# A change to a kernel

A Trainium2 kernel in raw Bass. Each change is traced through the code before it is run; then its result is given, and at the end why.

## The inputs

From the reference program:

~~~python
D_MODEL = 1024
BATCH = 1
SEQ = 512
DEPTH = 1
MEM_LEN = 256
HD = 64
SB_HEADS = 8
FOX_HEADS = 8
MEM_HEADS = 4
MEM_HD = 128
D_SB = SB_HEADS * HD
D_FOX = FOX_HEADS * HD
D_MEM = MEM_HEADS * MEM_HD
N_BRANCH = 3
D_FF = 4 * D_MODEL
BLOCK_Q = 128
EPS = 1e-6
NEG_INF = -1e30
SPLITS = (D_SB, D_SB, D_SB, D_FOX, D_FOX, D_FOX, FOX_HEADS, D_MEM, N_BRANCH * D_MODEL)
D_IN = sum(SPLITS)
CHUNK = 64
A_HEADS = 8
A_DK = 128
A_DV = 128
A_QK = A_HEADS * A_DK
A_VW = A_HEADS * A_DV
CONV_K = 4
A_CONV_CH = 2 * A_QK + A_VW
B_HEADS = 16
B_DH = 64
B_W = B_HEADS * B_DH
BAND_CHUNKS = 8
BAND_LEN = (BAND_CHUNKS + 1) * CHUNK
MAX_REL = 256
N_REL = (CHUNK - 1) + MAX_REL + 1
M_HEADS = 4
M_DH = D_MODEL // M_HEADS
D_FF_2 = ((8 * D_MODEL + 3 * 256 - 1) // (3 * 256)) * 256
IN_SPLITS = (A_QK, A_QK, A_VW, A_VW, A_HEADS, A_HEADS, B_W, B_W, B_W, D_MODEL, D_MODEL)
N_IN = sum(IN_SPLITS)
_drawn_inputs = setup_inputs
def setup_inputs(seed=0):
    out = dict(first_inputs(seed))
    for name, value in second_inputs(seed + 1).items():
        if name != "x":
            out[name + "_2"] = value
    return out
def setup_inputs(seed=0):
    import zlib
    import numpy as np
    out = dict(_drawn_inputs(seed))
    spreads = {}
    factors = {'g_mix_norm': 5.003,
     'g_mem_norm': 8.0,
     'g_fox_q': 8.0,
     'g_fox_k': 8.0,
     'g_mem_q': 8.0,
     'g_mem_k': 8.0,
     'g_mlp_norm': 3.028,
     'norm_mix_2': 7.69,
     'head_norm_2': 8.0,
     'rel_bias_2': 3.099,
     'norm_xattn_2': 8.0,
     'norm_mem_2': 8.0,
     'norm_ffn_2': 19.347,
     'norm_final_2': 8.059}
    for name, (base, spread) in spreads.items():
        noise = np.random.default_rng([zlib.crc32(name.encode()), seed]).standard_normal(out[name].shape)
        drawn = base * np.exp(spread * noise) if base else spread * noise
        out[name] = __import__('jax').numpy.asarray(drawn.astype(out[name].dtype))
    for name, factor in factors.items():
        out[name] = (out[name] * factor).astype(out[name].dtype)
    return out
~~~

## The kernel

This version passes the check below. Parts that the changes do not touch are left out, as marked.

~~~python
from collections import Counter
from contextlib import ExitStack
from dataclasses import dataclass, field
from itertools import islice, repeat
import concourse.bass as bass
from concourse import mybir
F32 = mybir.dt.float32
F32R = mybir.dt.float32r
I32 = mybir.dt.int32
BF16 = mybir.dt.bfloat16
ACT = mybir.ActivationFunctionType
ALU = mybir.AluOpType
AX = mybir.AxisListType
T = 512
D = 1024
# ... lines 16 to 32 left out
CB = {"ident": (0, 128), "strict": (128, 128), "causal": (256, 128), "incl": (384, 128), "chunk": (512, 128)}
NCB = 640
# ... lines 35 to 67 left out
def constants():
# ... lines 69 to 87 left out
    cb = np.zeros((128, NCB), np.float32)
    cb[:, 0:128] = r == c
    cb[:, 128:256] = np.where(r >= c, NEG, 0.0)
    cb[:, 256:384] = np.where(c > r, NEG, 0.0)
    cb[:, 384:512] = np.where(c >= r, 0.0, NEG)
    cb[:, 512:640] = np.where(c > r, 0.0, NEG)
    return cf, cb
@dataclass(eq=False)
class Use:
    place: str
    freed: list
    bank: int = -1
    before: list = field(default_factory=list)
@dataclass(eq=False)
class Gemm:
    name: str
    col: int
    ks: list
    src: str
    ev: str
    a: dict
    use: Use
    n: int = T
    uses: list = field(default_factory=list)
    blocks: dict = field(default_factory=dict)
# ... lines 113 to 119 stand in the diff
        "sm_p": "mp_p xa_p", "sm_t": "mp_t xa_t", "o_hi": "m_hi", "o_lo": "m_lo", "r_ln": "nr_ln", "r": "nr",
        "pe_rms": "pe_nrms"}
SEM = {event: name for name, events in SAME.items() for event in events.split()}
class Hand:
    def __init__(self, k, engine):
        self.k, self.engine, self.tail, self.waited = k, engine, None, {}
    def up(self, name, *keys, by=1):
        sem = SEM.get(name, name)
        n = self.k.count[sem] = self.k.count[sem] + by
        for key in keys:
            self.k.values[name, key] = n
        self.tail = name, n
        return self.k.sem(sem), by
    def fresh(self, name, key):
        n, name = 1 if self.k.first else self.k.values[name, key], SEM.get(name, name)
        if self.waited.get(name, 0) >= n:
            return False
        self.waited[name] = n
        return True
class Kernel:
    def __init__(self, nc, ctx, dram, values, tails):
        self.nc, self.ctx, self.dram, self.values, self.tails = nc, ctx, dram, values, tails
        self.count, self.sems, self.open = Counter(), {}, []
        self.first = not values
        bank = lambda i, n=1: ctx.enter_context(nc.psum_tensor(f"bank{i}", [128, n * T], F32))
# ... lines 145 to 155 left out
    def at(self, name, key):
        return self.sem(name), 1 if self.first else self.values[name, key]
# ... lines 158 to 170 left out
    def cb(self, name):
        o, w = CB[name]
        return self.cbt[:, o:o + w]
    def sb(self, name, shape, dt=F32):
        cm = self.nc.sbuf_tensor(name, shape, dt)
        self.open.append(cm)
        return cm.__enter__()
# ... lines 178 to 181 left out
        sb, two = self.sb, range(2)
# ... lines 183 to 214 left out
        sb, half = self.sb, T // 2
# ... lines 216 to 218 left out
    def allocate_block1(self):
        sb, two = self.sb, range(2)
        flat = lambda t: t[:].rearrange("p a b -> p (a b)")
# ... lines 222 to 239 left out
        self.sbh = [flat(o)[:, 0:1280] for o in self.ofx]
# ... lines 241 to 247 left out
        self.fxst = [sb(f"fxst{i}", [128, 4]) for i in two]
        self.fxzb = [sb(f"fxzb{i}", [128, T]) for i in two]
        self.mmst = sb("mmst", [128, 8])
        self.close(m1)
        self.mg1 = sb("mgh", [128, 8, T], F32R), sb("mgl", [128, 8, T], F32R)
        self.b1buf = [self.q[1][:], self.k[1][:], flat(self.v[0]), flat(self.v[1]), flat(self.mk)[:, 0:T], flat(self.mk)[:, T:]]
        self.close(m2)
    def allocate_block2(self):
        sb, two = self.sb, range(2)
        self.ya = sb("ya", [128, 8, T])
        m1 = len(self.open)
        self.oa = sb("oah", [128, 8, T], F32R), sb("oal", [128, 8, T], F32R)
        self.onr2 = sb("onr2", [128, 128], F32R)
        self.cx = [sb(f"cx{i}", [128, T + 3]) for i in two]
        self.q2 = [sb(f"gq2{i}", [128, T]) for i in range(3)]
        self.g3 = [{n: sb(f"g{n}{i}", [128, T]) for n in "qkv"} for i in two]
        self.gz = [sb(f"gz_{i}", [128, T]) for i in range(3)]
        self.gcell = [{n: sb(f"c{n}{i}", [128, T]) for n in ("qd", "kd", "u", "wt")} for i in two]
        for i, c in enumerate(self.gcell):
            c["s"], c["eg"] = sb(f"cs{i}", [128, 128]), sb(f"ceg{i}", [128, 4])
            c["uu"] = [sb(f"cuu{i}{f}", [128, 128]) for f in two]
            c["pt"] = sb(f"cpt{i}", [128, T])
        self.gbc, self.factors = sb("gbc", [128, 2 * T]), sb("gfac", [128, 5, 256])
# ... lines 271 to 276 stand in the diff
        self.close(m1)
        self.ob = sb("obh", [128, 8, T], F32R), sb("obl", [128, 8, T], F32R)
        self.bgate = [sb(f"bgate{i}", [128, T]) for i in range(6)]
        m3 = len(self.open)
        self.bq, self.bk = [sb(f"bq{i}", [128, T]) for i in two], [sb(f"bk{i}", [128, T]) for i in two]
        self.bv, self.bvT = [sb(f"bv{i}", [128, 4, 128]) for i in two], sb("bvT", [128, T])
        self.band = [sb(f"band{i}", [128, T]) for i in range(4)]
        self.bd = {n: [sb(f"bd{n}{i}", [128, w]) for i in two] for n, w in (("p", T), ("pt", T), ("st", 4), ("zb", T))}
        self.close(m3)
        self.mg2 = sb("mg2h", [128, 8, T], F32R), sb("mg2l", [128, 8, T], F32R)
        self.b2buf = [sb(f"b2g{i}", [128, T])[:] for i in range(6)]
        self.memx2 = sb("memx2", [128, 8, NM])
    def allocate_xattn(self):
        sb, two = self.sb, range(2)
        self.mk2, self.mv2 = sb("mk2", [128, 8, NM]), sb("mv2", [128, 2, 1024])
        self.o3 = sb("o3h", [128, 8, T], F32R), sb("o3l", [128, 8, T], F32R)
        self.mh2 = sb("mhh2", [128, 8, NM], F32R), sb("mhl2", [128, 8, NM], F32R)
        self.raw2 = [sb(f"mraw2{i}", [128, NM]) for i in two]
        self.xq = [sb(f"xq{i}", [128, T]) for i in range(6)]
        self.xa = {n: [sb(f"xa{n}{i}", [128, w]) for i in two] for n, w in (("p", T), ("pt", T), ("st", 4))}
        self.nm2 = sb("nm2r", [128, NM]), sb("nm2acc", [128, NM]), [sb(f"nm2tmp{i}", [128, NM]) for i in two]
def st(kind, what, *uses):
    return kind, what, uses
# ... lines 300 to 341 left out
class Norm:
# ... lines 343 to 346 left out
    scale: float
# ... lines 348 to 377 left out
class Schedule:
# ... lines 379 to 402 left out
    def proj(self, name, col, out, place, ph, scale=1.0, bank="gemm"):
        key = (name, col, 0)
        return self.gemm(name, col, range(8), ("H", ph), "h", place, [("dve_ev", key)], out=out, scale=scale, bank=bank)
# ... lines 406 to 409 left out
    def norm(self, no, out, u_out, raw, raw_ref, ones, scale, gain, n=T, bank="b7", split=None):
        k = self.k
        sq, r = k.sqb[0][:, 0:n], k.sqb[1][:, 0:n]
        o = Norm(no, out, raw, ones, scale, gain, n, raw_ref, sq, r, Use("sqb0", [("hn_lo", no) if split else ("pe_hn", no)]),
# ... lines 414 to 420 left out
    def halved_norm(self, no, out, u_out, raw, raw_ref, ones, scale, gain):
        k = self.k
        o = Norm(no, out, raw, k.onr[ones][:], scale, gain, T, raw_ref, k.sqb[0][:], k.sqb[1][:], Use("sqb0", [("hn_lo", no)]),
# ... lines 424 to 435 left out
    def values(self, name, col, ph, vT, place_vT, out, u_out, bank="gemm"):
# ... lines 437 to 449 left out
    def first(self):
        k = self.k
        q, kk = (self.proj("w_in", c, b[0][:], Use(n, self.done2("sb", 0)), "mix", scale=s, bank=p)
# ... lines 453 to 470 left out
    def seven(self, no, name, cols, ev, ph, a):
        n = self.nseven = self.nseven + 1
        bank = [2, 5][n % 2]
        u = {"X": Use(f"b{bank}", [("sv_21", no)]), "V": Use(f"b{bank + 1}", [("sv_11", no)]), "Y": Use(f"b{bank + 2}", [("sv_12", no)]),
             "p0": Use("sv_p0", [("sv_11", no)]), "p1": Use("sv_p1", [("sv_22", no)]), "p2": Use("sv_p2", [("sv_12", no)])}
# ... lines 476 to 485 left out
        at = PLACES[ev == "up"]
# ... lines 487 to 560 left out
    def sb_proj(self, p):
        k, s = self.k, p % 2
        d = self.done2("sb", p)
        return [(self.proj("w_in", 128 * p, k.q[s][:], Use(f"q{s}", d), "mix", scale=0.125), None),
                (self.proj("w_in", 512 + 128 * p, k.k[s][:], Use(f"k{s}", d), "mix"), None),
                self.values("w_in", 1024 + 128 * p, "mix", k.vT, "vT", k.v[s], Use(f"v{s}", d))]
    def normed(self, no, out, u_out, s, col, ones, scale, gain):
        k = self.k
        r, key = k.qr[s][:], ("w_in", col, 0)
        return (self.proj("w_in", col, r, Use(f"qr{s}", [("hn_out", no)]), "mix"),
                self.halved_norm(no, out, u_out, r, ("dve_ev", key), ones, scale, gain))
# ... lines 572 to 578 left out
    def fox_forget(self, key):
# ... lines 580 to 584 left out
        u = Use("spare", [("ff_row", 0)])
        fb = [Use(f"fb{h}", [("sm_mx", (("fox", h // 2, h % 2), 3))]) for h in range(4)]
        yield [st("ff_row", u, u)] + [st("fox_rows", (h, fb[h]), fb[h]) for h in range(4)]
# ... lines 588 to 599 left out
        use = Use("b6", [(n, (src, p, x)) for n in ("o_hi", "o_lo") for x in range(2)])
# ... lines 601 to 625 left out
    def gated(self, tag, ph, gates, branches, bufs, pre, late=False):
# ... lines 627 to 629 left out
        for m in range(4 if tag == "a2" else 0, 8):
            A = bufs[2 + m % 2]
            uA = Use(f"cu{m % 2}" if tag == "a2" else f"{tag}acc{m % 2}", [("gt_copy", m)] if tag == "a2" else [("sp_hi", (mg, m)), ("sp_lo", (mg, m))])
            for j, ((gname, gcol), (bname, src, nk)) in enumerate(zip(gates, branches)):
                gkey, bkey = (gname, gcol + 128 * m, 0), (bname, 128 * m, 0)
# ... lines 635 to 637 left out
                if (m, j) not in pre:
                    yield from self.gate(gname, gcol + 128 * m, s, Use(f"{tag}s{n % 2}", [("dve_ev", bkey)]), ph)
# ... lines 640 to 658 left out
    def block1(self):
# ... lines 660 to 687 left out
        gcol = (3592, 4616, 5640)
        pre, early = {}, (("q0", k.q[0]), ("k0", k.k[0]), ("vT", k.vT), ("qr0", k.qr[0]), ("qr1", k.qr[1]))
        def pre_gates():
            for n, (place, b) in enumerate(early):
                m, j = divmod(n, 3)
                pre[m, j] = b[:], place
                yield self.proj("w_in", gcol[j] + 128 * m, b[:], Use(place, []), "mix"), None
# ... lines 695 to 705 left out
        yield from self.gated("b1", "mix", [("w_in", c) for c in gcol],
# ... lines 707 to 720 left out
                                       uses=[Use(f"f1t{(t + x) % 4}", [("sp_hi", ("u1", t + x)), ("sp_lo", ("u1", t + x))])]) for x in range(2))
                        yield from self.seven(("up", t), name, (col, col + 128), "up", "mlp", a)
                    continue
                g = self.gemm(name, col, range(8), ("H", "mlp"), "up", Use(f"f1t{t % 4}", [("sp_hi", ("u1", t)), ("sp_lo", ("u1", t))]),
                              [("dve_ev", (name, col, 0))], b=k.f1t[t % 4], t=t, free=free)
                if c == 0:
                    yield from islice(g, 1)
                    yield [st("sv_q", ("mlp", m // 2)) if m % 2 == 0 else st("sv_t", ("mlp", m // 2))]
                yield from self.after_seven(g, m % 2 and SEVEN[0][4 * c + (m + 1) // 2:][:m < 7] == "7")
            yield from self.after_seven(self.residual("w_ff_down", "u1", range(8 * c, 8 * c + 8), "mix2" if c == 3 else None, "norm_mix_2",
                                                      ("w_ff_up", 4096 - 128, 0)))
        yield [st("fence", "gdn")]
    def gdn_scalars(self):
        u = Use("b5", [("gs_be", 0)])
        yield from repeat([], 3)
        yield [st("gs_in", u, u)]
        yield from repeat([], 5)
        u = Use("b7", [("gs_er", 0)])
        yield [st("gs_cols", u, u)]
        ub, ub2 = Use("b7", [("gs_row", 0)]), Use("b6", [("gs_row", 1)])
        rows = Use("gbc", self.gbc_freed(0))
        yield [st("gs_rows", (ub, ub2), ub, ub2)]
# ... lines 743 to 749 stand in the diff
            us = []
            yield [st("sig", (items, us)), st("tables", None)]
            if items[0][0] == "v":
                yield [st("mark", ("silu", items[0][1]))]
        def later(g):
            return silus(("v", g, k.g3[g % 2]["v"], ("conv", ("v", g))), ("z", g, k.gz[g % 3], ("dve_ev", ("w_in_2", 3072 + 128 * g, 0))))
        if h == 8:
            return [], later(7)
        work = []
        for n in "kqv":
            j, x = "qkv".index(n), CX[n]
            work.append((self.proj("w_in_2", 128 * (8 * j + h), k.cx[x][:, 3:3 + T], Use(f"cx{x}", [("conv", (n, h))]), "mix2"), None))
        work.append((self.proj("w_in_2", 3072 + 128 * h, k.gz[h % 3][:], Use(f"gz{h % 3}", [("gs_oz", h)]), "mix2"), None))
        freed = {"q": [("pe_qk", h), ("gp_qd", h), ("gq2", h)], "k": [("pe_ktr", h)], "v": [("pe_vtr", h)]}
        def conv(n):
            yield [st("need", ("w_in_2", 128 * (8 * "qkv".index(n) + h), 0))]
            u = Use(f"g{n}{s}", freed[n])
            yield [st("conv", (n, h, 0, u), u)]
            for x in range(1, 4):
                yield [st("conv", (n, h, x, None))]
        def unit(n, g):
            b = k.g3[s][n][:]
# ... lines 772 to 785 left out
    def gdn_prep(self, h):
# ... lines 787 to 790 left out
        side = [[st("gp_eg", (h, u), U("eg", "gRk", ("gp_egc", h), ("gp_qd", h))), self.decay(h, "incl", ("gp_pt", h))],
# ... lines 792 to 795 left out
        if h < 7:
            r = Use("gbc", self.gbc_freed(h + 1))
# ... lines 798 to 805 left out
        tail = [self.sub(h + 1), self.decay(h + 1, "chunk", ("gp_lt", h + 1))] if h < 7 else []
# ... lines 807 to 811 left out
    def decay(self, h, mask, freed):
        u = Use("gD", [freed])
        return st("decay", (h, mask, u), u)
# ... lines 815 to 842 left out
    def block2(self):
# ... lines 844 to 854 left out
        yield [st("none", None, *(Use(n, [("st_rows", 0)]) for n in ("gD", "gL")))]
        yield [self.sub(0), self.decay(0, "chunk", ("gp_lt", 0))]
# ... lines 857 to 867 left out
        def proj(p):
            s, d = p % 2, self.done2("band", p)
            return [self.values("w_in_2", 6160 + 128 * p, "mix2", k.bvT, "bvT", k.bv[s], Use(f"bv{s}", d)),
                    (self.proj("w_in_2", 4112 + 128 * p, k.bq[s][:], Use(f"bq{s}", d), "mix2", scale=0.125), None),
# ... lines 872 to 1043 left out
def tensor_program(k, pe):
    hand = Hand(k, "pe")
    at, up, fresh = k.at, hand.up, hand.fresh
    bank = [b[:] for b in k.banks]
# ... lines 1048 to 1056 left out
    def wait(*refs):
        for ref in refs:
            if fresh(*ref):
                pe.wait_ge(*at(*ref))
# ... lines 1061 to 1101 left out
        for use in w.uses if x == 0 else ():
# ... lines 1103 to 1119 left out
    def seven(p, i):
        use = p.uses["XYXVXYX"[i]]
        if i in (0, 1, 3):
            free(use)
        elif i == 2:
            pe.wait_ge(*at("sv_p0", p.no))
        elif i == 4:
            pe.wait_ge(*at("sv_p2", p.no))
        elif i == 5:
            pe.wait_ge(*at("sv_p1", p.no))
# ... lines 1130 to 1132 left out
        for j in range(UNIT):
# ... lines 1134 to 1138 left out
            else:
                n = {1: 0, 2: 1, 4: 2, 6: 3}[i]
                hi, lo = seven["th"][:, 4 * n + j, :], seven["tl"][:, 4 * n + j, :]
                hi_ref, lo_ref = ("sv_th", (p.ph, j, n)), ("sv_tl", (p.ph, j, n))
# ... lines 1143 to 1202 left out
    def sb_scores(two):
        p = two[0].i
        s2 = p % 2
        wait(("dve_ev", ("w_in", 128 * p, 0)), ("dve_ev", ("w_in", 512 + 128 * p, 0)), ("cb", 0), ("ld_cg", 0))
# ... lines 1207 to 1213 left out
        for o in two:
            for s in (0, 1, 3, 2):
                i = mm(sb_regions(o)[s][:, 0:128], k.cb("ident"), k.cb("strict"), False, False)
# ... lines 1217 to 1249 left out
    def soft_scores(two, b):
# ... lines 1251 to 1263 left out
        if fox:
            for o in two:
                i = mm(bank[2 + o.hh][:, 128 * b:n], k.cb("ident"), k.cb("causal"), False, True)
# ... lines 1267 to 1451 left out
        for use in uses:
# ... lines 1453 to 1459 left out
    for kind, a in k.order:
# ... lines 1461 to 1496 left out
        elif kind == "ff_row":
# ... lines 1498 to 1532 left out
def scalar_program(k, act):
    hand = Hand(k, "act")
    at, up, fresh = k.at, hand.up, hand.fresh
    bank = [b[:] for b in k.banks]
# ... lines 1537 to 1540 left out
    def wait(*refs):
        for ref in refs:
            if fresh(*ref):
                act.wait_ge(*at(*ref))
    def tables():
        act.preload_act_table_set("natural_log_exp_and_others")
    def split_hi(u):
# ... lines 1548 to 1554 left out
        act.activation(k.whi[u % NSPLIT][:], k.source(u), ACT.Copy).then_inc(*up("whi", u))
# ... lines 1556 to 1566 left out
    def first_h(i):
        act.wait_ge(*at("ld_x%d" % i, 0))
        act.activation(k.hh[:, i, :], k.x[:, i, :], ACT.Copy, scale=k.vec("g_mix_norm", i)).then_inc(*up("h_hi", ("mix", i)))
    def next_h(ph, i, gain, src_ref, h_free, uses):
        src = k.x[:, i, :]
        act.wait_ge(*at(*src_ref))
        if gain:
            if h_free:
                wait(("pe_w", h_free))
            act.activation(k.hh[:, i, :], src, ACT.Copy, scale=k.vec(gain, i)).then_inc(*up("h_hi", (ph, i)))
# ... lines 1577 to 1579 left out
        if ph == "fin":
            act.activation(k.fout[:, i, :], src, ACT.Copy, scale=k.vec("norm_final_2", i)).then_inc(*up("fin", i))
# ... lines 1582 to 1585 left out
    def rsqrt(out, ssq, scale, name, key, done, done_key, eps=None):
        act.activation(out, ssq, ACT.Ln, scale=scale, bias=k.eps[:, 0:1] if eps is None else eps).then_inc(*up(name, key))
        act.wait_ge(*at(name, key))
        act.activation(out, out, ACT.Exp, scale=-0.5).then_inc(*up(done, done_key))
    R_FREE = {"mlp": ("w_in", 5640 + 896, 0), "mix2": ("w_ff_up", 4096 - 128, 0), "x2": ("w_in_2", 8208 + 896, 0),
              "ffn": ("w_mq_2", 896, 0), "fin": ("w_gate_up_2", 2816 + 128 * 21, 0)}
    def rms(ph, use):
# ... lines 1593 to 1597 left out
        rsqrt(k.R[:], bank[7], 1.0 / D, "r_ln", ph, "r", ph)
    def half_rms(c0, use):
# ... lines 1600 to 1603 left out
        rsqrt(k.R[:, half], bank[use.bank][:, half], 1.0 / D, "r_ln", ("fin", c0), "r", ("fin", c0))
    def mem_rms(w, use):
        act.wait_ge(*at("pe_nrms", w))
        rsqrt((k.nm1, k.nm2)[w - 1][0][:], bank[use.bank][:, 0:NM], 1.0 / D, "nr_ln", w, "nr", w)
    def mem_hi(w, i):
        tmp, hi = (k.nm1, k.nm2)[w - 1][2][i % 2], (k.mh1, k.mh2)[w - 1][0]
        act.wait_ge(*at("nout", (w, i)))
        act.activation(hi[:, i, :], tmp[:], ACT.Copy).then_inc(*up("sp_hi", (("mem", w), i)))
# ... lines 1612 to 1615 left out
    def norm_split(o, use):
        free(use)
        act.wait_ge(*at(*(o.summed or ("hn_sq", o.no))))
        act.activation(o.split[0], o.sq, ACT.Copy).then_inc(*up("hn_hi", o.no))
    def norm_rsqrt(o):
        free(o.u_r)
        act.wait_ge(*at("pe_hn", o.no))
        rsqrt(o.r, bank[o.u_bank.bank][:, 0:o.n], o.scale, "hn_ln", o.no, "hn_r", o.no, o.eps)
    def turn(o):
# ... lines 1625 to 1628 left out
        act.activation(o.out, src, ACT.Copy).then_inc(*up("act_turn", o.no))
    def evict(g, place):
        a, o = g.a, bank[g.use.bank][:, 0:g.n]
        if g.ev == "copy":
# ... lines 1633 to 1635 left out
            act.activation(a["out"], o, ACT.Copy).then_inc(*up("act_ev", g.key))
# ... lines 1637 to 1641 left out
        elif g.ev == "half":
# ... lines 1643 to 1647 left out
            act.activation(k.fout[:, 7, half], k.x[:, 7, half], ACT.Copy, scale=k.vec("norm_final_2", 7)).then_inc(*up("fin", (7, a["c0"])))
        elif g.ev == "up":
# ... lines 1650 to 1652 left out
            act.activation(a["b"][:], a["b"][:], ACT.Square).then_inc(*up("up_sq", a["t"]))
            act.wait_ge(*at("up_sq", a["t"]))
            act.activation(k.u1[0][:, a["t"] % 16, :], a["b"][:], ACT.Copy).then_inc(*up("sp_hi", ("u1", a["t"])))
# ... lines 1656 to 1659 left out
        elif g.ev == "times":
# ... lines 1661 to 1663 left out
            act.activation(k.u2[0][:, a["t"] % 16, :], a["s"][:], ACT.Copy).then_inc(*up("sp_hi", ("u2", a["t"])))
    def seven_keep(p, i):
# ... lines 1666 to 1670 left out
        act.activation(out, bank[p.uses["XYX"[i]].bank][:, 0:T // 2], ACT.Copy).then_inc(*up("sv_p%d" % i, p.no))
    def seven_turned(ph, j):
        seven = k.seven[ph == "ffn"]
        for n in range(4):
            act.wait_ge(*at("sv_q", (ph, j, n)))
            act.activation(seven["th"][:, 4 * n + j, :], seven["t"][n], ACT.Copy).then_inc(*up("sv_th", (ph, j, n)))
    def seven_ev(p, x):
# ... lines 1678 to 1682 left out
        elif p.ev == "up":
            if a["free"]:
                wait(("pe_w", a["free"]))
            act.activation(a["b"][:], a["b"][:], ACT.Square).then_inc(*up("up_sq", a["t"]))
            act.wait_ge(*at("up_sq", a["t"]))
            act.activation(k.u1[0][:, a["t"] % 16, :], a["b"][:], ACT.Copy).then_inc(*up("sp_hi", ("u1", a["t"])))
    def seven_u2(p, x):
# ... lines 1690 to 1693 left out
        act.activation(k.u2[0][:, a["t"] % 16, :], a["s"][:], ACT.Copy).then_inc(*up("sp_hi", ("u2", a["t"])))
# ... lines 1695 to 1697 left out
    def merge(tag, m, A, ref):
# ... lines 1699 to 1702 left out
        act.activation((k.mg1 if tag == "b1" else k.mg2)[0][:, m, :], A, ACT.Copy).then_inc(*up("sp_hi", (mg, m)))
    wide = [512, 512, 256]
    def sb_log(o):
        A = k.sbA[o.hh][:]
        act.wait_ge(*at("sb_abs", o.no))
        act.activation(A, A, ACT.Exp, scale=-1.0).then_inc(*up("sb_e", o.no))
        act.wait_ge(*at("sb_e", o.no))
        act.activation(A, A, ACT.Ln, bias=1.0).then_inc(*up("sb_ln", o.no))
    def sb_high(o):
        free(o.uses["H"])
        act.wait_ge(*at("sb_sp", o.no))
        act.activation(k.sbh[o.hh], k.sbA[o.hh][:], ACT.Copy).then_inc(*up("sb_hi", o.no))
    def sb_weights(o):
# ... lines 1716 to 1718 left out
        for b in range(3):
            act.activation(W[:, 512 * b:512 * b + wide[b]], bank[2 + 3 * o.hh + b][:, 0:wide[b]], ACT.Exp).then_inc(*up("act_w", (o.no, b)))
    def out_hi(o):
# ... lines 1722 to 1728 left out
        act.activation(hi[pb:pb + 64, o.i, :], src[pb:pb + 64, :], ACT.Copy).then_inc(*up("o_hi", (o.src, o.i, o.hh)))
    def soft_exp(o, b):
# ... lines 1731 to 1734 left out
        act.activation(P[:, 0:n], zb[:, 0:n], ACT.Exp, scale=0.125 if fox else 1.0, bias=s[:, 1:2], accum_out=s[:, 2:3]).then_inc(*up("sm_p", (o.no, b)))
    def soft_turn(o, b):
# ... lines 1737 to 1740 left out
        act.activation(PT, bank[4 + o.hh][:, 0:n], ACT.Copy).then_inc(*up("sm_t", (o.no, b)))
    half = [bank[7][:, NM * j:NM * j + NM] for j in range(2)]
    def pair_exp(n, u):
        act.wait_ge(*at("mp_nm", n))
        for j in range(2):
            free(u["p", j])
            act.activation(k.sbW[j][:, 2 * T:], half[j], ACT.Exp, scale=128 ** -0.5, bias=k.mmst[:, 2 + j:3 + j],
                           accum_out=k.mmst[:, 4 + j:5 + j]).then_inc(*up("mp_p", (n, j)))
    def pair_turn(n, u):
        for j in range(2):
            free(u["pt", j])
            wait(("mp_tr", n))
            act.activation(k.sbA[j][:, 2 * T:], half[j], ACT.Copy).then_inc(*up("mp_t", n))
    def pair_out(n, u):
        c = slice(256 * (n % 2), 256 * (n % 2) + 256)
        act.wait_ge(*at("mp_o", n))
        act.activation(k.om[0][:, n // 2, c], bank[7][:, 0:256], ACT.Copy).then_inc(*up("m_hi", (n // 2, n % 2)))
    def cross_exp(i, b, u, n):
# ... lines 1759 to 1761 left out
        act.activation(k.xa["p"][w][:, 0:NM], bank[2 + w][:, 0:NM], ACT.Exp, scale=1 / 16, bias=k.xa["st"][w][:, 1:2],
                       accum_out=k.xa["st"][w][:, 2:3]).then_inc(*up("xa_p", (i, b)))
    def cross_turn(i, b, u, n):
        w = b // 2
        free(u["pt", n])
        act.wait_ge(*at("pe_xt", (i, b)))
        act.activation(k.xa["pt"][w][:, 0:NM], bank[4 + w][:, 0:NM], ACT.Copy).then_inc(*up("xa_t", (i, b)))
    def cross_out(i):
        wait(("pe_xo", (i, 1)), ("pe_xo", (i, 3)))
        for j in range(2):
            act.activation(k.o3[0][:, 2 * i + j, :], bank[6 + j], ACT.Copy).then_inc(*up("o_hi", ("o3", 2 * i + j)))
    def softplus(x, e, tag):
        act.wait_ge(*at("sp_abs", tag))
        act.activation(e[:], e[:], ACT.Exp, scale=-1.0).then_inc(*up("sp_e", tag))
        act.wait_ge(*at("sp_e", tag))
        act.activation(e[:], e[:], ACT.Ln, bias=1.0).then_inc(*up("sp_ln", tag))
    def forget_row(use):
        act.wait_ge(*at("pe_frow", 0))
        act.activation(k.fr[0:8, :], bank[use.bank][0:8, :], ACT.Copy, scale=-8.0).then_inc(*up("ff_row", 0))
    def gdn_in():
        softplus(k.al, k.ale, "al")
        act.activation(k.ea[:], k.vrow("a_log_2"), ACT.Exp).then_inc(*up("gs_ea", 0))
        softplus(k.be, k.bee, "be")
    def gdn_cols():
        flat = lambda t: t[:].rearrange("p b h -> p (b h)")
        act.wait_ge(*at("gs_bl", 0))
# ... lines 1788 to 1793 stand in the diff
        act.activation(flat(k.bgcol), flat(k.bgcol), ACT.Exp).then_inc(*up("gs_bgcol", 0))
        act.wait_ge(*at("gs_sc", 0))
        act.activation(flat(k.scol), flat(k.scol), ACT.Exp).then_inc(*up("gs_scol", 0))
    def gdn_rows():
        act.wait_ge(*at("pe_grow", 0))
        act.activation(k.ya[0:8, 0, :], bank[7][0:8, :], ACT.Copy).then_inc(*up("gs_row", 0))
        act.wait_ge(*at("pe_grow", 1))
# ... lines 1801 to 1807 stand in the diff
        act.activation(k.q2[h % 3][:], k.g3[h % 2]["q"][:], ACT.Square, scale=128 * EPS ** 0.5).then_inc(*up("gq2", h))
    def sigmoids(items, uses):
        for e, (n, g, buf, ref) in enumerate(items):
            wait(ref)
            act.activation(buf[:], buf[:], ACT.Silu).then_inc(*up("silu", (n, g)))
    def prep_eg(h, u):
        free(u["eg"])
        act.wait_ge(*at("ld_gbc", h))
        act.activation(k.gRk, k.gbc[:, 0:T], ACT.Exp).then_inc(*up("gp_eg", h))
    def prep_uw(h, u):
        C = k.gcell[h % 2]
        free(u["u"])
        act.wait_ge(*at("pe_u", h))
        act.activation(C["u"][:], bank[3], ACT.Copy).then_inc(*up("gp_u", h))
        free(u["wt"])
        act.wait_ge(*at("pe_wt", h))
        act.activation(C["wt"][:], bank[4], ACT.Copy).then_inc(*up("gp_wt", h))
    halves = k.pair34[:].rearrange("p (k c) -> p k c", k=2)
    def prep_level(h, n, u):
        if n < 5:
            act.wait_ge(*at("gp_E", (h, n + 1)))
            act.activation(k.gL.rearrange("p (k c) -> p k c", k=2), halves[:, :, 0:256], ACT.Copy).then_inc(*up("gp_Z", (h, n + 1)))
        else:
            act.wait_ge(*at("gp_y22", h))
            out = k.gE[64:128, 256:512].rearrange("p (k c) -> p k c", k=2)
            act.activation(out, halves[64:128, :, 256:384], ACT.Copy).then_inc(*up("gp_R", h))
    def prep_y12(h, u):
        act.wait_ge(*at("pe_y12", h))
        out = k.gY[0:64].rearrange("p (b c) -> p b c", c=128)[:, :, 64:128]
        act.activation(out, bank[5][0:64, 0:256].rearrange("p (b c) -> p b c", c=64), ACT.Copy).then_inc(*up("gp_y12", h))
    def scan_out(h, u):
        free(u["oT"])
        act.wait_ge(*at("pe_po", (h, 3)))
        act.activation(k.goT, bank[6], ACT.Copy).then_inc(*up("gc_o", h))
    def scan_hi(h):
        act.wait_ge(*at("gs_oz", h))
        act.activation(k.oa[0][:, h, :], k.goT, ACT.Copy).then_inc(*up("sp_hi", ("oa", h)))
    for kind, a in k.order:
# ... lines 1846 to 1858 left out
        elif kind == "consts_in":
            act.wait_ge(*at("ld_cf", 0))
            act.wait_ge(*at("ld_cg", 0))
            act.activation(k.cfr[:, 0:128], k.cf("ntri"), ACT.Copy).then_inc(*up("cfr", 0))
            act.activation(k.cfr[:, 128:256], k.cf("nones"), ACT.Copy).then_inc(*up("cfr", 0))
            act.activation(k.onr["ones"][:], k.cf("ones"), ACT.Copy).then_inc(*up("onr", 0))
            act.activation(k.onr["pair"][:], k.cf("pair"), ACT.Copy).then_inc(*up("onr", 0))
# ... lines 1866 to 1873 left out
        elif kind == "wide_ev":
            for t in (1, 0):
                act.wait_ge(*at("pe_w", ("wide", a.no, t)))
                act.activation(a.out[:, t, :], bank[a.uses[t].bank][:], ACT.Copy).then_inc(*up("mv", a.no + (t,)))
# ... lines 1878 to 1893 left out
        elif kind == "gdn_start":
            act.activation(k.onr2[:], k.cf("ones"), ACT.Copy).then_inc(*up("onr2", 0))
# ... lines 1896 to 1931 left out
        elif kind == "ff_row":
# ... lines 1933 to 1939 left out
        elif kind == "decay":
            decay(*a)
# ... lines 1942 to 1945 left out
        elif kind == "gp_eg":
# ... lines 1947 to 1963 left out
def vector_program(k, dve):
    hand = Hand(k, "dve")
    at, up, fresh = k.at, hand.up, hand.fresh
    bank = [b[:] for b in k.banks]
    r4 = lambda t: t.rearrange("p (b c) -> p b c", c=128)
# ... lines 1969 to 1972 left out
    def wait(*refs):
        for ref in refs:
            if fresh(*ref):
                dve.wait_ge(*at(*ref))
    def tt(out, a, b, op):
        return dve.tensor_tensor(out, a, b, op)
# ... lines 1979 to 1988 left out
    def seven_sum(p, i):
        a, c, d, b = (k.stage[n % NSTAGE][:] for n in p.loads)
        s1, s2, s3, s4 = (s[:] for s in k.seven[p.ph == "ffn"]["s"])
        out, x, y, op = {1: (s1, c, d, ALU.add), 2: (s2, s1, a, ALU.subtract), 4: (s3, c, a, ALU.subtract), 5: (s4, b, s2, ALU.subtract)}[i]
# ... lines 1993 to 2001 left out
    def split_lo(u):
        dve.wait_ge(*at("whi", u))
        tt(k.wlo[u % NSPLIT][:], k.source(u), k.whi[u % NSPLIT][:].bitcast(F32), ALU.subtract).then_inc(*up("wlo_dve", u))
# ... lines 2005 to 2009 left out
    def h_lo(ph, i, gain):
        dve.wait_ge(*at("h_hi", (ph, i)))
        stt(k.hl[:, i, :], k.x[:, i, :], k.vec(gain, i), k.hh[:, i, :].bitcast(F32), ALU.mult, ALU.subtract).then_inc(*up("h_lo", (ph, i)))
    def times_r(out, ps, scale):
        return stt(out, ps, scale, k.R[:], ALU.mult, ALU.mult)
    def evict(g):
# ... lines 2016 to 2020 left out
        if g.ev in ("h", "gate"):
            free(g.uses[0])
            dve.wait_ge(*at("pe_w", g.key))
            times_r(a["out"], o, a.get("scale", 1.0)).then_inc(*up("dve_ev", g.key))
        elif g.ev == "branch":
# ... lines 2026 to 2030 left out
            if j:
                dve.wait_ge(*at("dve_ev", g.key))
                tt(A, A, a["t"], ALU.add).then_inc(*up("gt_add", (a["tag"], a["m"], j)))
        elif g.ev == "res":
            m = a["m"]
            dve.wait_ge(*at("pe_w", g.key))
            tt(k.x[:, m, :], o, k.x[:, m, :], ALU.add).then_inc(*up("dve_ev", g.key))
            if a["ph"] and a["gain"]:
                h_lo(a["ph"], m, a["gain"])
        elif g.ev == "half":
            x = k.x[:, 7, a["c0"]:a["c0"] + T // 2]
            dve.wait_ge(*at("pe_w", g.key))
            tt(x, o, x, ALU.add).then_inc(*up("dve_ev", g.key))
# ... lines 2044 to 2059 left out
    def seven_turned(ph, j):
# ... lines 2061 to 2065 left out
        tt(q[0], x12, x11, ALU.subtract).then_inc(*up("sv_d", (ph, j)))
# ... lines 2067 to 2069 left out
        stt(q[1], x22, g2, q[0], ALU.mult, ALU.subtract).then_inc(*up("sv_q", (ph, j, 1)))
        dve.wait_ge(*at("sv_q", (ph, j, 1)))
        stt(q[2], x11, g1, q[1], ALU.mult, ALU.subtract).then_inc(*up("sv_q", (ph, j, 2)))
        stt(q[3], x21, g2, q[1], ALU.mult, ALU.subtract).then_inc(*up("sv_q", (ph, j, 3)))
    def seven_turned_lo(ph, j):
        t = k.seven[ph == "ffn"]
        q = t["t"]
        for n in range(4):
            dve.wait_ge(*at("sv_th", (ph, j, n)))
            tt(t["tl"][:, 4 * n + j, :], q[n], t["th"][:, 4 * n + j, :].bitcast(F32), ALU.subtract).then_inc(*up("sv_tl", (ph, j, n)))
    def seven_post(p, i):
# ... lines 2081 to 2091 left out
        if i == 3:
            dve.wait_ge(*at("sv_p0", p.no))
            dve.wait_ge(*at("pe_w", ("sv", (p.no, 3))))
            tt(b1[:, h0], V, kept[0], ALU.add).then_inc(*up("sv_11", p.no))
        elif i == 4:
            dve.wait_ge(*at("sv_p1", p.no))
            dve.wait_ge(*at("pe_w", ("sv", (p.no, 4))))
            tt(b2[:, h1], X, kept[1], ALU.add).then_inc(*up("sv_22", p.no))
        elif i == 5:
            dve.wait_ge(*at("sv_p2", p.no))
            dve.wait_ge(*at("pe_w", ("sv", (p.no, 5))))
            tt(b1[:, h1], Y, kept[2], ALU.add).then_inc(*up("sv_12", p.no))
# ... lines 2104 to 2126 left out
    def merge(tag, m, A, ref):
# ... lines 2128 to 2130 left out
        elif tag == "b2":
            dve.wait_ge(*at(*ref))
            tt(A, A, k.ya[:, m, :], ALU.add).then_inc(*up("gt_ya", m))
    def add_square(i):
        if i:
# ... lines 2136 to 2138 left out
            tt(k.acc[:], k.acc[:], k.sqb[i % 2][:], ALU.add).then_inc(*up("acc_mix", ("mix", i)))
    def mem_add(w, i, use):
        if i:
# ... lines 2142 to 2145 left out
            tt(acc, acc, k.sqb[i % 2][:, 0:NM], ALU.add).then_inc(*up("mem_add", (w, i)))
    def mem_norm(w, i, gain):
# ... lines 2148 to 2154 left out
        if i:
            hi, lo = (k.mh1, k.mh2)[w - 1]
            dve.wait_ge(*at("sp_hi", (("mem", w), i - 1)))
            tt(lo[:, i - 1, :], tmp[(i - 1) % 2][:], hi[:, i - 1, :].bitcast(F32), ALU.subtract).then_inc(*up("mem_lo", (w, i - 1)))
    def norm_square(o):
        if o.halves:
# ... lines 2161 to 2165 left out
            tt(o.halves[1], o.sq, o.halves[0].bitcast(F32), ALU.subtract).then_inc(*up("hn_lo", o.no))
    def norm_split(o):
        dve.wait_ge(*at("hn_hi", o.no))
        tt(o.split[1], o.sq, o.split[0].bitcast(F32), ALU.subtract).then_inc(*up("hn_lo", o.no))
# ... lines 2170 to 2181 left out
    def sb_softplus(o):
        dve.wait_ge(*at("sb_ln", o.no))
        for b in range(3):
            s = k.sbA[o.hh][:, 512 * b:512 * b + wide[b]]
            i = stt(s, bank[2 + 3 * o.hh + b][:, 0:wide[b]], 0.0, s, ALU.max, ALU.add)
        i.then_inc(*up("sb_sp", o.no))
    def sb_low(o):
        free(o.uses["L"])
        dve.wait_ge(*at("sb_hi", o.no))
        tt(k.sbl[o.hh][:], k.sbA[o.hh][:], k.sbh[o.hh].bitcast(F32), ALU.subtract).then_inc(*up("sb_lo", o.no))
    def out_lo(o):
# ... lines 2193 to 2196 left out
        tt(lo[pb:pb + 64, o.i, :], src[pb:pb + 64, :], hi[pb:pb + 64, o.i, :].bitcast(F32), ALU.subtract).then_inc(*up("o_lo", (o.src, o.i, o.hh)))
# ... lines 2198 to 2201 left out
    def soft_max(o, b):
        n, h, fox = 128 * b + 128, 2 * o.i + o.hh, o.kind == "fox"
        P, zb, s = soft_bufs(o)
        bias = (k.fb if fox else k.band)[h % 4][:, 0:n]
# ... lines 2206 to 2209 left out
        dve.tensor_tensor_reduce(zb[:, 0:n], bank[2 + o.hh][:, 0:n], bias if fox else bias[:, ::-1], 1.0, -3e38,
                                 ALU.add, ALU.max, s[:, 0:1]).then_inc(*up("sm_mx", (o.no, b)))
# ... lines 2212 to 2233 left out
    def pair_out(n, u):
        c = slice(256 * (n % 2), 256 * (n % 2) + 256)
        dve.wait_ge(*at("m_hi", (n // 2, n % 2)))
        tt(k.om[1][:, n // 2, c], bank[7][:, 0:256], k.om[0][:, n // 2, c].bitcast(F32), ALU.subtract).then_inc(*up("m_lo", (n // 2, n % 2)))
# ... lines 2238 to 2252 left out
    def cross_out(i):
        for j in range(2):
            t = 2 * i + j
            dve.wait_ge(*at("o_hi", ("o3", t)))
            tt(k.o3[1][:, t, :], bank[6 + j], k.o3[0][:, t, :].bitcast(F32), ALU.subtract).then_inc(*up("o_lo", ("o3", t)))
    def biased(out, v, name):
        return tt(out[:], v, k.vrow(name).unsqueeze(1).to_broadcast([128, 4, 8]), ALU.add)
# ... lines 2260 to 2263 left out
    def softplus_end(x, e, tag, name):
        dve.wait_ge(*at("sp_ln", tag))
        stt(x[:], x[:], 0.0, e[:], ALU.min, ALU.subtract).then_inc(*up(name, 0))
    def forget_in(use):
        dve.wait_ge(*at("pe_small", "fox"))
        biased(k.lf, small(use)[:, :, 0:8], "b_forget").then_inc(*up("ff_b", 0))
        dve.wait_ge(*at("ff_b", 0))
        softplus_abs(k.lf, k.lfe, "lf")
        softplus_end(k.lf, k.lfe, "lf", "ff_lf")
    def gdn_in(use):
        dve.wait_ge(*at("pe_small", "gdn"))
        biased(k.al, small(use)[:, :, 0:8], "dt_bias_2").then_inc(*up("gs_be", 0))
        dve.tensor_copy(k.be[:], small(use)[:, :, 8:16]).then_inc(*up("gs_be", 0))
        dve.wait_ge(*at("gs_be", 0))
        dve.tensor_scalar(k.al[:], k.al[:], -1.0, None, ALU.mult).then_inc(*up("gs_neg", 0))
        dve.wait_ge(*at("gs_neg", 0))
        softplus_abs(k.al, k.ale, "al")
        softplus_end(k.al, k.ale, "al", "gs_sp")
        dve.wait_ge(*at("gs_sp", 0))
        dve.wait_ge(*at("gs_ea", 0))
        tt(k.al[:], k.al[:], k.ea[:].unsqueeze(1).to_broadcast([128, 4, 8]), ALU.mult).then_inc(*up("gs_al", 0))
        softplus_abs(k.be, k.bee, "be")
# ... lines 2286 to 2292 stand in the diff
        tt(flat(k.scol), flat(k.al), flat(k.be), ALU.add).then_inc(*up("gs_sc", 0))
    def conv(n, h, part, use):
        j = "qkv".index(n)
        o, cx, c = k.g3[h % 2][n][:], k.cx[CX[n]], 8 * j + h
        w = [k.vec("conv_w_2", 24 * x + c) for x in range(4)]
        if part == 0:
            free(use)
            wait(("dve_ev", ("w_in_2", 128 * c, 0)))
            dve.tensor_scalar(o, cx[:, 0:T], w[0], None, ALU.mult).then_inc(*up("conv", (n, h, 0)))
        else:
            x = part
            dve.wait_ge(*at("conv", (n, h, x - 1)))
            stt(o, cx[:, x:x + T], w[x], o, ALU.mult, ALU.add).then_inc(*up("conv", (n, h, x), *([(n, h)] if x == 3 else [])))
    def bc(col, h):
        return col[:, :, h:h + 1].to_broadcast([128, 4, 128])
    def const4(name, n=0):
        return k.cf(name, 64 * n, 64).unsqueeze(1).to_broadcast([128, 4, 64])
    def c4(t):
        return t.rearrange("p (b c) -> p b c", c=64)
    def prep_kk(h, u):
        free(u["E"])
        dve.wait_ge(*at("gp_m", h))
        dve.wait_ge(*at("pe_kk", h))
        tt(k.gM, bank[4], k.gM, ALU.mult).then_inc(*up("gp_P", (h, 0)))
        dve.wait_ge(*at("gp_P", (h, 0)))
# ... lines 2318 to 2324 stand in the diff
    def eye4(r):
        return k.cf("eye")[r].unsqueeze(1).unsqueeze(1).to_broadcast([64, 2, 2, 64])
    halves = k.pair34[:].rearrange("p (k c) -> p k c", k=2)
    def prep_level(h, n, u):
        if n < 5:
            dve.wait_ge(*at("pe_lz", (h, n)))
            lev = k.cf("lev", 64 * (n + 1), 64).unsqueeze(1).unsqueeze(1).to_broadcast([128, 2, 2, 64])
            src = halves[:, :, 256:384].rearrange("p k (b c) -> p k b c", c=64)
            dve.copy_predicated(blocks4(k.factors[:, n, :]), lev.bitcast(I32), src).then_inc(*up("gp_E", (h, n + 1)))
        else:
            free(u["Y"])
            dve.wait_ge(*at("pe_lz", (h, n)))
            for f, name in ((1, "gp_y22"), (0, "gp_Y")):
                r, c = slice(64 * f, 64 * f + 64), slice(64 * f, 64 * f + 64)
                out = k.gY[r].rearrange("p (b k c) -> p k b c", k=2, c=128)[:, :, :, c]
                src = halves[r, :, 0:256].rearrange("p k (b c) -> p k b c", c=128)[:, :, :, c]
                tt(out, eye4(r), src, ALU.add).then_inc(*up(name, h))
    def prep_qd(h, u):
        C, q = k.gcell[h % 2], k.g3[h % 2]["q"]
        free(u["egc"])
        dve.wait_ge(*at("gp_eg", h))
        dve.tensor_copy(C["eg"][:], k.gRk[:, 127:T:128]).then_inc(*up("gp_egc", h))
        free(u["qd"])
# ... lines 2348 to 2354 stand in the diff
        wait(("gs_bgcol", 0))
        free(u["Rk"])
        dve.wait_ge(*at("pe_ktr", h))
        tt(r4(k.gRk), r4(bank[2]), bc(k.bgcol, h), ALU.mult).then_inc(*up("gp_rk", h))
        free(u["kd"])
        tt(r4(k.gcell[h % 2]["kd"][:]), r4(bank[2]), bc(k.ercol, h), ALU.mult).then_inc(*up("gp_kd", h))
    def prep_rv(h, u):
        free(u["Rv"])
        dve.wait_ge(*at("pe_vtr", h))
        tt(r4(k.gRv), r4(bank[2]), bc(k.bcol, h), ALU.mult).then_inc(*up("gp_rv", h))
    def scan_u(h, n, u):
        C = k.gcell[h % 2]
        dve.wait_ge(*at("pe_cw", (h, n)))
        tt(C["uu"][n % 2][:], C["u"][:, 128 * n:128 * n + 128], bank[7][:, 0:128], ALU.subtract).then_inc(*up("gc_u", (h, n)))
    def scan_s(h, n, u):
        if n == 3:
            return
        C = k.gcell[h % 2]
        if n == 0:
            free(u["S"])
        dve.wait_ge(*at("pe_cs", (h, n)))
        if n == 0:
            i = dve.tensor_copy(C["s"][:], bank[7][:, 128:256])
        else:
            wait(("gc_s", (h, n - 1)))
            i = stt(C["s"][:], C["s"][:], C["eg"][:, n:n + 1], bank[7][:, 128:256], ALU.mult, ALU.add)
# ... lines 2381 to 2485 left out
def pool_program(k, pool):
    hand = Hand(k, "pool")
    at, up, fresh = k.at, hand.up, hand.fresh
# ... lines 2489 to 2492 left out
    def wait(*refs):
        for ref in refs:
            if fresh(*ref):
                pool.wait_ge(*at(*ref))
    def tt(out, a, b, op):
        return pool.tensor_tensor(out, a, b, op)
    def feed(i, engine):
        u = i + 2
        if engine == "pool" and u < len(k.operands):
            pool.wait_ge(*at("whi", u))
            tt(k.wlo[u % NSPLIT][:], k.source(u), k.whi[u % NSPLIT][:].bitcast(F32), ALU.subtract).then_inc(*up("wlo_pool", u))
    def add_square(tag, i, acc, sq):
        if i:
# ... lines 2506 to 2508 left out
            tt(acc, acc, sq, ALU.add).then_inc(*up("acc_add", (tag, i)))
    def mem_add(i):
        if i:
# ... lines 2512 to 2515 left out
            tt(acc, acc, k.sqb[i % 2][:, 0:NM], ALU.add).then_inc(*up("mem_add1", (1, i)))
    def low(key, lo, src, hi):
        pool.wait_ge(*at("sp_hi", key))
        tt(lo, src, hi.bitcast(F32), ALU.subtract).then_inc(*up("sp_lo", key))
    def evict(g):
        a = g.a
        if g.ev == "res" and a["ph"]:
            add_square(a["ph"], a["m"], k.acc[:], k.sqb[a["m"] % 2][:])
        elif g.ev == "up":
            t = a["t"]
            low(("u1", t), k.u1[1][:, t % 16, :], a["b"][:], k.u1[0][:, t % 16, :])
        elif g.ev == "times":
            t = a["t"]
            low(("u2", t), k.u2[1][:, t % 16, :], a["s"][:], k.u2[0][:, t % 16, :])
    def seven_ev(p, x):
        t = p.a[x]["t"]
        if p.ev == "up":
            low(("u1", t), k.u1[1][:, t % 16, :], p.a[x]["b"][:], k.u1[0][:, t % 16, :])
        elif p.ev == "times":
            low(("u2", t), k.u2[1][:, t % 16, :], p.a[x]["s"][:], k.u2[0][:, t % 16, :])
    def merge(tag, m, A, ref):
        if tag != "a2":
            hi, lo = k.mg1 if tag == "b1" else k.mg2
            low(("mg1" if tag == "b1" else "mg2", m), lo[:, m, :], A, hi[:, m, :])
    def r4(t):
        return t.rearrange("p (b c) -> p b c", c=128)
# ... lines 2542 to 2554 stand in the diff
        tt(r4(k.gM), over(k.cf("sub")), k.scol[:, :, h:h + 1].to_broadcast([128, 4, 128]), ALU.mult).then_inc(*up("gp_m", h))
    def scan_sum(h, sq):
        wait(("gq2", h))
        pool.wait_ge(*at("hn_sq", ("oa", h)))
        tt(sq, sq, k.q2[h % 3][:], ALU.add).then_inc(*up("oq", h))
    def scan_gate(h):
        wait(("silu", ("z", h)))
        pool.wait_ge(*at("hn_out", ("oa", h)))
        tt(k.goT, k.goT, k.gz[h % 3][:], ALU.mult).then_inc(*up("gs_oz", h))
        low(("oa", h), k.oa[1][:, h, :], k.goT, k.oa[0][:, h, :])
    for kind, a in k.order:
        if kind == "feed":
            feed(*a)
        elif kind == "nsq" and a[0] == 1:
            mem_add(a[1])
        elif kind == "consts":
            pool.wait_ge(*at("ld_cb", 0))
            pool.tensor_copy(k.cbt[:], k.cbf[:]).then_inc(*up("cb", 0))
        elif kind == "ev":
            evict(a)
        elif kind == "merge":
            merge(*a)
        elif kind == "decay":
            decay(*a)
# ... lines 2579 to 2596 left out
def sync_program(k, sp):
    hand = Hand(k, "sp")
    at, up, fresh = k.at, hand.up, hand.fresh
# ... lines 2600 to 2618 left out
    def setup():
# ... lines 2620 to 2627 left out
        load(k.cbf[:], d["cb"], "ld_cb")
# ... lines 2629 to 2636 left out
    for kind, a in k.order:
# ... lines 2638 to 2646 left out
        elif kind == "ff_row":
            sp.wait_ge(*at("ff_row", 0))
# ... lines 2649 to 2656 left out
        elif kind == "gs_store":
            sp.wait_ge(*at("gs_row", 0))
            sp.wait_ge(*at("gs_row", 1))
            for r in range(2):
                load(d["rows"][:, r, :], k.ya[0:8, r, :], "st_rows")
        elif kind == "gdn_rows":
# ... lines 2663 to 2667 left out
            load(k.gbc[:], spread("rows", h, 0, [[1, 2 * T]]), "ld_gbc", h)
# ... lines 2669 to 2709 left out
def kernel(**inputs):
# ... lines 2711 to 2716 left out
    arrays["cf"], arrays["cb"] = constants()
# ... lines 2718 to 2748 left out
~~~

## The check

Each version is built for the chip and then run in the instruction-level simulator with its race detector on. The run must end, and the outputs must be finite and agree with the reference within bounds. A version can fail by a data race, a semaphore race, a deadlock, NaN or inf, wrong values, a read of memory that it has not written, or a refusal by the build. The simulator fills memory that was never written with NaN and refuses most reads of bytes that still belong to an earlier tile.

## Change 1, to the kernel above

~~~diff
--- before.py
+++ after.py
@@ -113,7 +113,7 @@
     @property
     def key(self):
         return (self.name, self.col, self.ks[0]) + ((self.a["c0"],) if "c0" in self.a else ())
-SAME = {"act_small": "gs_bcol gs_g gs_ea gs_ercol gs_bgcol gs_scol gs_row ff_row sp_e sp_ln sv_p0 sv_p1 sv_p2 sv_th up_sq",
+SAME = {"act_small": "gs_ng gs_bcol gs_g gs_ea gs_ercol gs_bgcol gs_scol gs_row ff_row sp_e sp_ln sv_p0 sv_p1 sv_p2 sv_th up_sq",
         "dve_small": "gs_be gs_neg gs_sp gs_al gs_bl gs_er gs_bg gs_sc sp_abs ff_b ff_lf eps cx0 sv_sum sv_d sv_q sv_tl sv_11 sv_12 sv_21 sv_22",
         "pe_small": "pe_frow pe_gcol pe_grow", "pe_s": "mp_z xa_s", "pe_pt": "mp_tr pe_xt", "pe_pv": "mp_o pe_xo",
         "sm_mx": "mp_mx xa_mx", "sm_nm": "mp_nm xa_nm", "sm_rc": "mp_rc xa_rc", "sm_n": "mp_n xa_n",
@@ -271,6 +271,7 @@
         self.al, self.be, self.ea = sb("al", [128, 4, 8]), sb("be", [128, 4, 8]), sb("ea", [128, 8])
         self.ale, self.bee = sb("ale", [128, 4, 8]), sb("bee", [128, 4, 8])
         self.bcol, self.bgcol, self.ercol = (sb(n, [128, 4, 8]) for n in ("bcol", "bgcol", "ercol"))
+        self.ngcol = sb("ngcol", [128, 4, 8])
         self.gcol, self.scol = sb("gcol", [128, 4, 8]), sb("scol", [128, 4, 8])
         self.gD, self.gL, self.gRv, self.gRk, self.gE, self.gY, self.gM, self.goT = (self.ya[:, i, :] for i in range(8))
         self.a2buf = [self.gcell[i][n][:] for n in ("qd", "u", "kd") for i in two]
@@ -743,7 +744,7 @@
         yield from repeat([], 8)
         yield [st("gs_store", None), st("gdn_rows", (0, rows), rows)]
     def gbc_freed(self, h):
-        return [("dc_sub", (h, "chunk")), ("gp_eg", h), ("dc_sub", (h, "incl"))]
+        return [("dc_mask", (h, "chunk")), ("gp_eg", h), ("dc_mask", (h, "incl"))]
     def gdn_proj(self, h):
         k, s = self.k, h % 2
         def silus(*items):
@@ -1788,6 +1789,7 @@
         act.activation(k.bcol[:], k.be[:], ACT.Exp).then_inc(*up("gs_bcol", 0))
         act.wait_ge(*at("pe_gcol", 0))
         act.activation(flat(k.gcol), bank[7][:, 0:32], ACT.Copy).then_inc(*up("gs_g", 0))
+        act.activation(flat(k.ngcol), bank[7][:, 0:32], ACT.Copy, scale=-1.0).then_inc(*up("gs_ng", 0))
         act.wait_ge(*at("gs_er", 0))
         act.activation(flat(k.ercol), flat(k.ercol), ACT.Exp).then_inc(*up("gs_ercol", 0))
         act.wait_ge(*at("gs_bg", 0))
@@ -1801,7 +1803,10 @@
         act.activation(k.ya[0:8, 1, :], bank[6][0:8, :], ACT.Copy).then_inc(*up("gs_row", 1))
     def decay(h, mask, u):
         act.wait_ge(*at("dc_mask", (h, mask)))
-        act.activation(k.gD, k.gD, ACT.Exp).then_inc(*up("decay", (h, mask)))
+        act.wait_ge(*at("gs_ng", 0))
+        for b in range(4):
+            D = k.gD[:, 128 * b:128 * b + 128]
+            act.activation(D, D, ACT.Exp, bias=k.ngcol[:, b, h:h + 1]).then_inc(*up("decay", (h, mask, b)))
     def query_square(h, use):
         free(use)
         wait(("silu", ("q", h)))
@@ -2286,7 +2291,7 @@
         softplus_end(k.be, k.bee, "be", "gs_bl")
     def gdn_cols():
         flat = lambda t: t[:].rearrange("p b h -> p (b h)")
-        dve.wait_ge(*at("gs_g", 0))
+        dve.wait_ge(*at("gs_ng", 0))
         tt(flat(k.ercol), bank[7][:, 32:64], flat(k.gcol), ALU.subtract).then_inc(*up("gs_er", 0))
         dve.wait_ge(*at("gs_bl", 0))
         tt(flat(k.bgcol), flat(k.gcol), flat(k.be), ALU.add).then_inc(*up("gs_bg", 0))
@@ -2318,7 +2323,7 @@
         ident = k.cf("ident").unsqueeze(1).to_broadcast([128, 4, 128])
         tt(r4(k.gE), ident, r4(k.gM), ALU.subtract).then_inc(*up("gp_E", (h, 0)))
         free(u["LT"])
-        dve.wait_ge(*at("decay", (h, "chunk")))
+        dve.wait_ge(*at("decay", (h, "chunk", 3)))
         stt(k.gL, bank[4], -1.0, k.gD, ALU.mult, ALU.mult).then_inc(*up("gp_lt", h))
     def blocks4(t):
         return t.rearrange("p (k b c) -> p k b c", k=2, b=2)
@@ -2348,7 +2353,7 @@
         wait(("silu", ("q", h)))
         tt(C["qd"][:], q[:], k.gRk, ALU.mult).then_inc(*up("gp_qd", h))
         free(u["pt"])
-        dve.wait_ge(*at("decay", (h, "incl")))
+        dve.wait_ge(*at("decay", (h, "incl", 3)))
         dve.wait_ge(*at("pe_qk", h))
         tt(C["pt"][:], bank[2], k.gD, ALU.mult).then_inc(*up("gp_pt", h))
     def prep_rk(h, u):
@@ -2542,13 +2547,10 @@
     def over(t):
         return t.unsqueeze(1).to_broadcast([128, 4, 128])
     def decay(h, mask, u):
-        gj = k.gcol[:, :, h:h + 1].to_broadcast([128, 4, 128])
         o = T if mask == "chunk" else 0
         free(u)
-        wait(("gs_g", 0), ("ld_gbc", h))
-        tt(r4(k.gD), r4(k.gbc[:, o:o + T]), gj, ALU.subtract).then_inc(*up("dc_sub", (h, mask)))
-        pool.wait_ge(*at("dc_sub", (h, mask)))
-        tt(r4(k.gD), r4(k.gD), over(k.cb(mask)), ALU.add).then_inc(*up("dc_mask", (h, mask)))
+        wait(("ld_gbc", h))
+        tt(r4(k.gD), r4(k.gbc[:, o:o + T]), over(k.cb(mask)), ALU.add).then_inc(*up("dc_mask", (h, mask)))
     def sub(h, u):
         free(u)
         wait(("gs_scol", 0))
~~~

### Trace

**Step 1. The hunks in order.**
- `SAME`: `gs_ng` joins the shared semaphore `act_small`.
- `allocate_block2`: new SBUF tensor `ngcol` [128, 4, 8] fp32, 128 bytes a partition, placed before `gcol` and `scol`.
- `gbc_freed`: the release events of `gbc` change from `dc_sub` to `dc_mask`, for chunk and incl.
- ScalarE `gdn_cols`: a second read of `bank[7][:, 0:32]`, scale -1.0, into `ngcol`, with increment `gs_ng`.
- ScalarE `decay`: one Exp of 512 columns becomes four of 128 with a bias pointer; `decay` is keyed by b.
- DVE `gdn_cols`: waits for `gs_ng` instead of `gs_g`.
- DVE `prep_kk` and `prep_qd`: wait for `(h, mask, 3)`.
- Pool `decay`: the subtraction, the `dc_sub` wait and the `gs_g` wait go; one add of `gbc` and the mask remains.

**Step 2. Semaphore naming.** Is `gs_ng` counted with one owner? `up` maps it through `SEM` to `act_small`. Every printed increment in that group (`gs_bcol`, `gs_g`, `gs_ea`, `sp_e`, `sv_th`, `up_sq` and so on) is issued by `act`. If `gs_g` brings the count to n, `gs_ng` brings it to n+1. The Trainium skill's tensor engine page states that the ScalarE queue is strict FIFO, and the increments ride on engine instructions, so they fire on completion. A wait for n+1 therefore needs both copies finished. Later values come from `count`, so they all shift by one together on the rebuild.

**Step 3. Space and placement.** From `ya` to `factors` the bytes per partition are 16384 + 32768 + 512 + 4120 + 6144 + 12288 + 6144 + 23584 + 4096 + 5120 = 111160. The small tensors add al 128, be 128, ea 32, ale and bee 256, three columns 384, gcol and scol 256: 112344. With `ngcol` this is 112472. After the closes the same function stacks ya 16384, ob 32768, bgate 12288, mg2 32768, b2buf 12288 and memx2 8192 (NM is 256 by `MEM_LEN`), which is 114688. The second stack already reaches further, so `ngcol` does not raise the peak. Its addresses fall where `memx2` later lies, as those of its neighbours `ercol` and `gcol` do. The last reader of `ngcol` is the incl decay of h = 7, which `gp_pt` for h = 7 waits out through `(7, "incl", 3)`. The wait before the `memx2` load is in lines left out.

**Step 4. Bank 7 in `gdn_cols`.** Can ScalarE's second read meet the DVE read of `bank[7][:, 32:64]`? Different columns do not help, because a bank and quadrant shared by two engines collides. The DVE line is now `dve.wait_ge(*at("gs_ng", 0))`, and `gs_ng` fires when the second read ends. ScalarE then waits for `gs_er` before `ercol`. The bank's Use is released by `gs_er`, which comes after `gs_ng`, so PE cannot enter early. The DVE operand `gcol` was written by the `gs_g` copy, earlier on the FIFO, and count n+1 covers it.

**Step 5. Cycle check for that wait.** `gs_ng` depends on `pe_gcol` and, earlier in the ScalarE queue, on `gs_bl`, which DVE raises in `gdn_in`, as `gs_g` does, and sits before the ScalarE wait for `gs_er`. DVE needs `gs_ng` to make `gs_er`. No loop arises.

**Step 6. The values.** The old exponent was (gbc - gcol[p, b, h]) + mask. The new one is 1·(gbc + mask) + ngcol[p, b, h], where ngcol is -1 times the same PSUM columns through the same `p b h` flattening. For b = 0, `D` is `gD` columns 0 to 127 with `ngcol[:, 0, h:h+1]`; for b = 2, columns 256 to 383; for b = 3, columns 384 to 511. The old broadcast `gcol[:, :, h:h+1]` over `r4(gD)` pairs b and columns the same way. Unmasked entries add 0.0, so gbc arrives unrounded. Masked ones add `NEG`, whose definition is left out; the old form added the same constant before Exp. The sign is right.

**Step 7. Legality of the operands.** `k.ngcol[:, b, h:h + 1]` is a [128, 1] fp32 SBUF pointer; ScalarE accepts a per-partition bias. It starts at byte 32b + 4h, a multiple of 4. Copy takes an immediate scale, as in `forget_row`. The Pool add has `gbc`, `cbt` and `gD`, all in SBUF, with no PSUM operand.

**Step 8. The bias read.** Is `ngcol` finished before ScalarE reads it as a scalar? A same-engine read of a fresh pointer operand can be stale without a wait. `act.wait_ge(*at("gs_ng", 0))` stands before the loop. The increment was issued much earlier in `gs_cols`, ahead of `gs_rows` and the first decay, so this wait cannot block for ever.

**Step 9. The `decay` counts.** Chunk of h = 0 takes the semaphore to 4, and DVE waits for 4. If incl follows, it gives 8. With 8 heads and 2 masks there are 64 increments, the last for `(7, "incl", 3)` or a chunk by order. `prep_kk` and `prep_qd` ask for b = 3, so all four in-place pieces have landed. Pieces touch disjoint columns, so they need no waits among themselves. Any use of the old two-part key would fail on rebuild; none is printed.

**Step 10. The removed Pool waits.** The `gs_g` wait protected `gcol`, which Pool no longer reads. Did it also guard the write of `gD`? `gD` is `ya[:, 0, :]`, whose rows 0 to 7 hold `gs_row`. The Use on `gD` released by `st_rows` precedes `decay(0, "chunk")`, and `free(u)` is kept. The removed self-wait on `dc_sub` guarded the in-place add's read of `gD`; the single add reads `gbc`, covered by `wait(("ld_gbc", h))`, and the mask.

**Step 11. The mask read.** Could Pool read `cbt` before its own copy ended? Previously the `dc_sub` self-wait stood just before this read. The copy raises `cb`; PE waits for `("cb", 0)` in `sb_scores`. The block 2 row matmuls follow on PE, then ScalarE's `gs_row`, the `st_rows` store after waits for both rows, and the `gD` release before `free(u)`. That chain reaches the Pool read. The copy and read also keep the same partitions, thus the same Q7 core.

**Step 12. Reuse of `gbc` and `gD`.** `gbc` for h+1 is loaded after `dc_mask` chunk, `gp_eg` and `dc_mask` incl of h. Those are exactly its three readers now: columns 512 to 1023, 0 to 511, and 0 to 511. `dc_mask` fires when the add has read and written. `gD` is rewritten only after `gp_lt` or `gp_pt`, each behind `decay` b = 3.

**Step 13. Weighing.** No fault was found. The riskiest new access is ScalarE's second read of bank 7 beside the DVE read, ordered by `dve.wait_ge(*at("gs_ng", 0))`; next is the bias read, ordered by the `gs_ng` self-wait. What remains unseen is a left-out reference to an old key and the order before `memx2`. The forecast is that the version will pass.

Verdict before the run: it passes the check (chance of passing: 93 in 100).

### Result

The version passed the check.

## Why change 1 passed

A near version failed with a data race:

~~~text
PsumBankConflict: PSUM bank conflict (core 0): DVE READ(bank7) and the earlier Activation READ(bank7) both use PSUM bank 7, partitions 0-31, and nothing orders them: the earlier instruction is Activation instruction #765 and engine DVE is only synchronized with Activation instructions through #764.
Prior Instruction I-4919 : ACT Activation out=[dt.float32@ngcol_set:[[32, 128], [1, 32]]] in=[dt.float32@bank7_set:[[512, 128], [1, 32]], 0, -1, 0] func=ActivationFunctionType.Copy  update:S[act_small]++1
[cut]
~~~

From that version to this one:

~~~diff
--- before.py
+++ after.py
@@ -2292,5 +2292,5 @@
     def gdn_cols():
         flat = lambda t: t[:].rearrange("p b h -> p (b h)")
-        dve.wait_ge(*at("gs_g", 0))
+        dve.wait_ge(*at("gs_ng", 0))
         tt(flat(k.ercol), bank[7][:, 32:64], flat(k.gcol), ALU.subtract).then_inc(*up("gs_er", 0))
         dve.wait_ge(*at("gs_bl", 0))
~~~

The change adds a second ScalarE read of bank 7, and that is where it could most easily have broken. Right after the `gs_g` copy, ScalarE reads `bank[7][:, 0:32]` again into `ngcol` and raises `gs_ng`. DVE then reads `bank[7][:, 32:64]` for `ercol`. The columns are disjoint, but the PSUM page says two engines on one bank and quadrant at once collide, reads against reads included.

The line that keeps them apart is `dve.wait_ge(*at("gs_ng", 0))`. `gs_ng` stands in the same `act_small` group one count above `gs_g`, and its increment is attached to the second copy. DVE therefore starts only once both ScalarE reads have finished. Its own `gs_er` then releases bank 7 through `Use("b7", [("gs_er", 0)])`, so the bank's next user also comes after both engines.

The near version differs only in that line, waiting for `gs_g`. Its message names the ScalarE Copy into `ngcol_set` as Activation #765, with DVE synchronized only through #764. That matches a wait which covers the first copy and misses the second. The rule comes from the message and from the PSUM page. Before the change, `gs_g` marked the only ScalarE read of that bank in `gdn_cols`, so waiting for it was enough.

On a chip. No chip run of this version is shown, and a pass in the simulator leaves that open.

The trace in hindsight. Step 4 decided it: it asked whether "ScalarE's second read" can meet the DVE read, refused disjoint columns as a defence, and closed the question with the `gs_ng` wait. Step 13 named the same pair as the riskiest, and the near version's message names exactly that pair. The sums in step 3 recount to 112472 and 114688 bytes, and the 64 increments in step 9 to 8 × 2 × 4. The pass settles, for the simulator, the doubts in step 3 (the wait before the `memx2` load), step 9 (a leftover two-part `decay` key) and step 6 (the unseen `NEG`), all of which rested on left-out lines.

To carry over. When a change adds another read of a PSUM bank on one engine, check that the other engine using that bank and quadrant waits for the increment of the last such read, or for a later increment that covers it, even where the columns are disjoint and both accesses are reads.
